# Output projection remainder: first token half moved into the filler tail, with re-planned tile slots, norm accumulators and early query products

A Trainium2 kernel in Tile, reviewed for correctness before it was run.

## The reference

~~~python
import jax, jax.numpy as jnp
from jax import lax
import numpy as np
D_MODEL = 1024
BATCH = 1
SEQ = 1024
DEPTH = 1
N_MEM = 256
D_MIX = D_MODEL
ML_HEADS = 4
ML_DH = D_MIX // 2 // ML_HEADS
ML_W = ML_HEADS * ML_DH
ML_CHUNK = 64
CONV_W = 4
FX_HEADS = 8
FX_DH = (D_MIX - ML_W) // FX_HEADS
FX_W = FX_HEADS * FX_DH
Q_BLOCK = 128
X_HEADS = 4
X_DH = D_MODEL // X_HEADS
D_FF = 4 * D_MODEL
EPS = 1e-6
IN_SIZES = (2 * ML_W, ML_W, ML_W, ML_HEADS, ML_HEADS, FX_W, FX_W, FX_W, FX_HEADS)
IN_COLS = 4 * ML_W + 2 * ML_HEADS + 3 * FX_W + FX_HEADS
kernel_name = "hymba_mlstm_fox_hybrid"
def rmsnorm(x, g):
    xf = x.astype(jnp.float32)
    y = xf * lax.rsqrt(jnp.mean(xf * xf, axis=-1, keepdims=True) + EPS)
    return (y * g.astype(jnp.float32)).astype(x.dtype)
def causal_conv(u, w, b):
    S = u.shape[1]
    up = jnp.pad(u, ((0, 0), (CONV_W - 1, 0), (0, 0)))
    out = b
    for j in range(CONV_W):
        out = out + up[:, j:j + S] * w[j]
    return out
def mlstm_chunkwise(q, k, v, ig, lf):
    B, S, H, dh = q.shape
    nc = S // ML_CHUNK
    k = k * (dh ** -0.5)
    def to_chunks(t):
        t = t.reshape((B, nc, ML_CHUNK) + t.shape[2:])
        return jnp.moveaxis(t, (1, 3), (0, 2))
    causal = jnp.tril(jnp.ones((ML_CHUNK, ML_CHUNK), dtype=bool))
    def body(carry, xs):
        C, n, m = carry
        qc, kc, vc, ic, fc = xs
        b = jnp.cumsum(fc, axis=-1)
        g = b[..., -1]
        dmat = b[..., :, None] - b[..., None, :] + ic[..., None, :]
        dmat = jnp.where(causal, dmat, -jnp.inf)
        m_inter = b + m[..., None]
        m_t = jnp.maximum(m_inter, jnp.max(dmat, axis=-1))
        scores = jnp.einsum('bhtd,bhsd->bhts', qc, kc) * jnp.exp(dmat - m_t[..., None])
        inter = jnp.exp(m_inter - m_t)
        num = (jnp.einsum('bhts,bhsd->bhtd', scores, vc)
               + inter[..., None] * jnp.einsum('bhed,bhtd->bhte', C, qc))
        den = scores.sum(-1) + inter * jnp.einsum('bhd,bhtd->bht', n, qc)
        h = num / jnp.maximum(jnp.abs(den), jnp.exp(-m_t))[..., None]
        a = g[..., None] - b + ic
        m_new = jnp.maximum(g + m, jnp.max(a, axis=-1))
        decay = jnp.exp(g + m - m_new)
        wa = jnp.exp(a - m_new[..., None])
        C_new = decay[..., None, None] * C + jnp.einsum('bhs,bhse,bhsd->bhed', wa, vc, kc)
        n_new = decay[..., None] * n + jnp.einsum('bhs,bhsd->bhd', wa, kc)
        return (C_new, n_new, m_new), h
    init = (jnp.zeros((B, H, dh, dh), jnp.float32), jnp.zeros((B, H, dh), jnp.float32),
            jnp.zeros((B, H), jnp.float32))
    _, hs = lax.scan(body, init, (to_chunks(q), to_chunks(k), to_chunks(v), to_chunks(ig), to_chunks(lf)))
    hs = jnp.moveaxis(hs, (0, 2), (1, 3))
    return hs.reshape(B, S, H, dh)
def forgetting_attention(q, k, v, lf):
    B, S, H, dh = q.shape
    nb = S // Q_BLOCK
    cT = jnp.cumsum(lf, axis=1).transpose(0, 2, 1)
    qb = q.reshape(B, nb, Q_BLOCK, H, dh).transpose(1, 0, 2, 3, 4)
    cb = cT.reshape(B, H, nb, Q_BLOCK).transpose(2, 0, 1, 3)
    kpos = jnp.arange(S)
    scale = dh ** -0.5
    def block(args):
        qi, ci, blk = args
        qpos = blk * Q_BLOCK + jnp.arange(Q_BLOCK)
        s = jnp.einsum('bqhd,bkhd->bhqk', qi, k, preferred_element_type=jnp.float32) * scale
        s = s + (ci[..., :, None] - cT[..., None, :])
        s = jnp.where(qpos[:, None] >= kpos[None, :], s, -jnp.inf)
        p = jax.nn.softmax(s, axis=-1)
        return jnp.einsum('bhqk,bkhd->bqhd', p.astype(v.dtype), v)
    out = lax.map(block, (qb, cb, jnp.arange(nb)))
    return out.transpose(1, 0, 2, 3, 4).reshape(B, S, H, dh)
def cross_attention(h, memn, w_q, w_kv, w_o):
    B, S, D = h.shape
    M = memn.shape[1]
    q = (h @ w_q).reshape(B, S, X_HEADS, X_DH)
    k, v = jnp.split(memn @ w_kv, 2, axis=-1)
    k = k.reshape(B, M, X_HEADS, X_DH)
    v = v.reshape(B, M, X_HEADS, X_DH)
    s = jnp.einsum('bqhd,bmhd->bhqm', q, k, preferred_element_type=jnp.float32) * (X_DH ** -0.5)
    p = jax.nn.softmax(s, axis=-1)
    o = jnp.einsum('bhqm,bmhd->bqhd', p.astype(v.dtype), v).reshape(B, S, D)
    return o @ w_o
def setup_inputs(seed: int = 0) -> dict:
    key = jax.random.key(seed)
    ks = jax.random.split(key, 24)
    f32 = jnp.float32
    def w(k, shape, fan_in):
        return jax.random.normal(k, shape, f32) * (fan_in ** -0.5)
    def gain(k, shape):
        return 1.0 + 0.1 * jax.random.normal(k, shape, f32)
    def small(k, shape):
        return 0.01 * jax.random.normal(k, shape, f32)
    return {
        "x": jax.random.normal(ks[0], (BATCH, SEQ, D_MODEL), f32),
        "mem": jax.random.normal(ks[1], (BATCH, N_MEM, D_MODEL), f32),
        "ln1": gain(ks[2], (DEPTH, D_MODEL)),
        "w_in": w(ks[3], (DEPTH, D_MODEL, IN_COLS), D_MODEL),
        "ml_conv_w": w(ks[4], (DEPTH, CONV_W, 2 * ML_W), CONV_W),
        "ml_conv_b": small(ks[5], (DEPTH, 2 * ML_W)),
        "ml_b_i": small(ks[6], (DEPTH, ML_HEADS)),
        "ml_b_f": 3.0 + 0.1 * jax.random.normal(ks[7], (DEPTH, ML_HEADS), f32),
        "ml_norm": gain(ks[8], (DEPTH, ML_W)),
        "fx_b_f": 3.0 + 0.1 * jax.random.normal(ks[9], (DEPTH, FX_HEADS), f32),
        "w_out": w(ks[10], (DEPTH, D_MIX, D_MODEL), D_MIX),
        "ln_x": gain(ks[11], (DEPTH, D_MODEL)),
        "ln_mem": gain(ks[12], (DEPTH, D_MODEL)),
        "w_xq": w(ks[13], (DEPTH, D_MODEL, D_MODEL), D_MODEL),
        "w_xkv": w(ks[14], (DEPTH, D_MODEL, 2 * D_MODEL), D_MODEL),
        "w_xo": w(ks[15], (DEPTH, D_MODEL, D_MODEL), D_MODEL),
        "ln2": gain(ks[16], (DEPTH, D_MODEL)),
        "w_ff1": w(ks[17], (DEPTH, D_MODEL, D_FF), D_MODEL),
        "w_ff2": w(ks[18], (DEPTH, D_FF, D_MODEL), D_FF),
        "ln_f": gain(ks[19], (D_MODEL,)),
    }
def reference(x, mem, ln1, w_in, ml_conv_w, ml_conv_b, ml_b_i, ml_b_f, ml_norm, fx_b_f, w_out,
              ln_x, ln_mem, w_xq, w_xkv, w_xo, ln2, w_ff1, w_ff2, ln_f):
    B, S, _ = x.shape
    splits = [int(v) for v in np.cumsum(IN_SIZES)[:-1]]
    for l in range(DEPTH):
        h = rmsnorm(x, ln1[l])
        z = h @ w_in[l]
        ml_qk, ml_v, ml_o, ml_i, ml_f, fx_q, fx_k, fx_v, fx_f = jnp.split(z, splits, axis=-1)
        ml_qk = jax.nn.silu(causal_conv(ml_qk, ml_conv_w[l], ml_conv_b[l]))
        mq, mk = jnp.split(ml_qk.astype(jnp.float32), 2, axis=-1)
        mq = mq.reshape(B, S, ML_HEADS, ML_DH)
        mk = mk.reshape(B, S, ML_HEADS, ML_DH)
        mv = ml_v.astype(jnp.float32).reshape(B, S, ML_HEADS, ML_DH)
        ig = ml_i.astype(jnp.float32) + ml_b_i[l].astype(jnp.float32)
        lf = jax.nn.log_sigmoid(ml_f.astype(jnp.float32) + ml_b_f[l].astype(jnp.float32))
        mh = mlstm_chunkwise(mq, mk, mv, ig, lf)
        mh = mh * lax.rsqrt(jnp.mean(mh * mh, axis=-1, keepdims=True) + EPS)
        mh = mh * ml_norm[l].astype(jnp.float32).reshape(ML_HEADS, ML_DH)
        ml_out = (mh.reshape(B, S, ML_W) * jax.nn.sigmoid(ml_o.astype(jnp.float32))).astype(x.dtype)
        fq = fx_q.reshape(B, S, FX_HEADS, FX_DH)
        fk = fx_k.reshape(B, S, FX_HEADS, FX_DH)
        fv = fx_v.reshape(B, S, FX_HEADS, FX_DH)
        flf = jax.nn.log_sigmoid(fx_f.astype(jnp.float32) + fx_b_f[l].astype(jnp.float32))
        fx_out = forgetting_attention(fq, fk, fv, flf).reshape(B, S, FX_W)
        x = x + jnp.concatenate([ml_out, fx_out], axis=-1) @ w_out[l]
        x = x + cross_attention(rmsnorm(x, ln_x[l]), rmsnorm(mem, ln_mem[l]), w_xq[l], w_xkv[l], w_xo[l])
        u = jax.nn.relu(rmsnorm(x, ln2[l]) @ w_ff1[l])
        x = x + (u * u) @ w_ff2[l]
    return rmsnorm(x, ln_f)
_drawn_inputs = setup_inputs
def setup_inputs(seed=0):
    import zlib
    import numpy as np
    out = dict(_drawn_inputs(seed))
    spreads = {}
    factors = {'ml_conv_b': 8.0,
     'ml_b_i': 64.0,
     'ml_b_f': 30.192,
     'fx_b_f': 31.696,
     'ln_x': 5.23,
     'ln_mem': 3.704}
    for name, (base, spread) in spreads.items():
        noise = np.random.default_rng([zlib.crc32(name.encode()), seed]).standard_normal(out[name].shape)
        drawn = base * np.exp(spread * noise) if base else spread * noise
        out[name] = __import__('jax').numpy.asarray(drawn.astype(out[name].dtype))
    for name, factor in factors.items():
        out[name] = (out[name] * factor).astype(out[name].dtype)
    return out
~~~

## The kernel before

This version passed the check below.

Parts that the change does not touch are left out, as marked.

~~~python
from contextlib import ExitStack, contextmanager
import numpy as np
import concourse.bass as bass
import concourse.tile as tile
from concourse import mybir
from concourse._compat import with_exitstack
F32 = mybir.dt.float32
F32R = mybir.dt.float32r
AF = mybir.ActivationFunctionType
ALU = mybir.AluOpType
PSUM = bass.MemoryType.PSUM
DRAM = bass.MemoryType.DRAM
COMPUTE = (mybir.EngineType.PE, mybir.EngineType.Activation, mybir.EngineType.DVE, mybir.EngineType.Pool)
P = 128
T = 1024
TH = 512
D = 1024
KT = D // P
NM = 256
MLH = 4
FXH = 8
FXD = 64
XH = 4
DFF = 4096
KX = 1
CA, CB = {0: (2, 2), 1: (1, 2), 2: (1, 4)}[KX]
EPS = 1e-6
BIG = 1e30
# ... lines 29 to 35 left out
def hybrid_layer(ctx: ExitStack, tc: tile.TileContext, a: dict, out: bass.AP):
    nc = tc.nc
    v, s, g = nc.vector, nc.scalar, nc.gpsimd
    pool = ctx.enter_context(tc.tile_pool(name="sb", bufs=1))
    psum = ctx.enter_context(tc.tile_pool(name="ps", bufs=1, space=PSUM))
    dram = ctx.enter_context(tc.tile_pool(name="dr", bufs=1, space=DRAM))
# ... lines 42 to 45 left out
    def sb(tag, shape, bufs, dt=F32):
        return pool.tile(shape, dt, tag=tag, name=name(tag), bufs=bufs)
    def act(dt=F32R):
        return sb("act", [P, 8, TH], 7, dt)
    def quarters(dt=F32):
        t = act(dt).rearrange("p (i a) b -> p i (a b)", i=4)
        return [t[:, i] for i in range(4)]
    BUFS = dict(a=1, b=2, c=2, d=2, e=2, f=2, p=2, y=1)
    def w4(shape=(P, 1024), dt=F32):
        t = sb("w4", [P, 1024], 5, dt)[: shape[0]]
        return t.rearrange("p (a b) -> p a b", b=shape[2]) if len(shape) == 3 else t
# ... lines 57 to 62 left out
    PBUFS = dict(sc=3, mm=1, m2=1, tp=2, ov=1)
    def ps_tile(tag):
        return psum.tile([P, 512], F32, tag=tag, name=name(tag), bufs=PBUFS[tag])
# ... lines 66 to 72 left out
    banks = ["mm", "tp", "m2", "tp"]
    def mm():
        tag = banks[turn[0] % len(banks)]
        turn[0] += 1
        return ps_tile(tag)
    def const(n, shape, dt=F32):
        return pool.tile(shape, dt, tag=n, name=n, bufs=1)
# ... lines 80 to 98 left out
    vec = const("vec", [P, a["vec"].shape[1]])
    def split(hi, lo, src, scale=None):
        if scale is None:
            s.activation(hi, src, AF.Copy)
# ... lines 103 to 109 left out
    def in_order(engines=COMPUTE):
# ... lines 111 to 114 left out
        for i in traced[start:]:
            if i.engine not in engines:
                continue
            if i.engine in last_of:
                tc.add_manual_dep(
# ... lines 120 to 124 left out
            last_of[i.engine] = i.name
    def rotate(*tags):
        spare[tags] = spare.get(tags, -1) + 1
        return w2(tags[spare[tags] % len(tags)])
    def weights(src, n=1024):
        return weight_parts(weight_load(src, n))
    last_raw = []
    def weight_load(src, n=1024):
        raw = sb("wr", [P, 1024], 2)[:, :n]
        last_raw[:] = [load(raw, src)]
        return raw
    def weight_parts(raw):
        n = raw.shape[1]
        hi = sb("wh", [P, 1024], 3, F32R)[:, :n]
        lo = sb("wl", [P, 1024], 3, F32R)[:, :n]
        split(hi, lo, raw)
        return hi, lo
    def mm3(ps, w, x, first, last, more=False):
        nc.tensor.matmul(ps, w[1], x[0], start=first, stop=False, skip_group_check=more)
        nc.tensor.matmul(ps, w[0], x[1], start=False, stop=False, skip_group_check=more)
        nc.tensor.matmul(ps, w[0], x[0], start=False, stop=last, skip_group_check=more)
    def both(pair, f):
        return f(pair[0]), f(pair[1])
    def rsqrt_guess(out_, sums, scale, n, over=None):
        var = col("var", n)
        if over is None:
# ... lines 151 to 170 left out
    def sum_cols(ps, src, n):
        for t in range(n):
            nc.tensor.matmul(ps[:, t : t + 1], src[:, t * P : (t + 1) * P], ones, start=True, stop=True)
    def square_sum(acc, x, first, by=s, add=v):
        sq = acc if first else w2("c")[:, : x.shape[-1]]
        if by is s:
# ... lines 177 to 179 left out
        if not first:
            add.tensor_tensor(out=acc, in0=sq, in1=acc, op=ALU.add)
    def rsqrt_sums(acc, r, nt, parts=1, bank=None, over=None, how=rsqrt_cols):
        ps = (bank or ov_)()
        for t in range(nt):
# ... lines 185 to 188 left out
    rowd = dram.tile([4, T], F32, name="rowd")
    def to_row(dst, cols, n, at, bank=None):
        ps = (bank or ov_)()
        nc.tensor.transpose(ps[:n, :P], cols, ident)
# ... lines 193 to 197 left out
    rcol = const("rcol", [P, 8])
    def proj(w, x, tiles, kn=KT, order=None, into=None):
        wv = both(w, lambda t: t.rearrange("p (k c) -> p k c", k=kn))
        for half, n in order or [(hf, n) for n in range(tiles) for hf in range(2)]:
# ... lines 202 to 205 left out
    VEC = {}
# ... lines 207 to 210 left out
    kxd = dram.tile([XH, P, 2, 2, NM], F32, name="kxd")
    vxd = dram.tile([XH, P, 2, 2, NM], F32, name="vxd")
    hmd = dram.tile([P, 2, KT, NM], F32, name="hmd")
# ... lines 214 to 262 left out
    GC = 16
    WV = 256 + GC
# ... lines 265 to 288 left out
    GW = 12
# ... lines 290 to 359 left out
    rows = dram.tile([MLH, T], F32, name="rows")
    left = dram.tile([MLH, TH], F32, name="left")
    gcol = const("gcol", [P, 8, MLH])
    emc = const("emc", [P, 8, MLH])
    decay = dram.tile([2, 2, GW, T], F32, name="decay")
# ... lines 365 to 462 left out
    mix = dram.tile([2, 2, P, KT, TH], F32, name="mix")
    facd = dram.tile([MLH, T], F32, name="facd")
# ... lines 465 to 532 left out
    fqk = dram.tile([2, 2, 4, P, T], F32, name="fqk")
# ... lines 534 to 542 left out
    fvd = dram.tile([FXH, P, 8, 2 * FXD], F32, name="fvd")
# ... lines 544 to 718 left out
    x1d = dram.tile([P, KT, TH], F32, name="x1d")
# ... lines 720 to 741 left out
    def key_unit(n):
        def run(ws):
            w = both(ws[0], lambda t: t.rearrange("p (k c) -> p k c", k=KT))
            ps = mm()
            for k in range(KT):
                mm3(ps[:, :NM], both(w, lambda t: t[:, k]), (hm[:, 0, k], hm[:, 1, k]), k == 0, k == KT - 1)
                yield 1.5, k == KT - 1, lambda: sink(ps)
        def sink(ps):
            t = rotate("p", "a").rearrange("p (e c) -> p e c", e=2)
            v.tensor_tensor(out=t[:, 1], in0=ps[:, :NM], in1=row_m, op=ALU.mult)
            def store():
# ... lines 753 to 756 left out
    def value_unit(hd):
        def run(ws):
            ws = [both(w, lambda t: t.rearrange("p (k c) -> p k c", k=4)) for w in ws]
            for t in range(2):
                ps = mm()[:, :NM]
                for k in range(KT):
                    x = (hm[:, 0, k, t * P : (t + 1) * P], hm[:, 1, k, t * P : (t + 1) * P])
                    mm3(ps, x, both(ws[k // 4], lambda z: z[:, k % 4]), k == 0, k == KT - 1)
                    yield 1.5, k == KT - 1, lambda: sink(t, ps)
        def sink(t, ps):
            o = rotate("p", "a").bitcast(F32R).rearrange("p (e c) -> p e c", e=2)
            split(o[:, 0], o[:, 1], ps, rcol_m[:, t : t + 1])
            load(vxd[hd, :, t], o.bitcast(F32))
        return [a["w_xv"][hd, i] for i in range(2)], run
    def out_unit(hf, n):
        def run(ws):
            x = kept[:, n]
            if hf:
                x = rotate("p", "b", "a", "p", "b")
                load(x, a["x"][:, n, TH:])
            w = both(ws[0], lambda t: t.rearrange("p (k c) -> p k c", k=MLH + KX))
            ps = mm()
            for k in range(MLH + KX):
                mm3(ps, both(w, lambda t: t[:, k]), mixes[hf][k], k == 0, k == MLH + KX - 1)
                yield 3.0, k == MLH + KX - 1, lambda: sink(x, ps)
        def sink(x, ps):
            v.tensor_tensor(out=x, in0=ps, in1=x, op=ALU.add)
# ... lines 784 to 789 left out
    units += [out_unit(hf, n) for hf in range(2) for n in range(KT)]
    sources = [(u, src) for u, (srcs, _) in enumerate(units) for src in srcs]
    raws_, cuts_, halves, asked, slots = [], {}, [0], [], [0]
    SETTLE = 4
    def raw_load():
        n = len(raws_)
        if n < len(sources):
            src = sources[n][1]
            raw = sb("wr", [P, 1024], 2)[:, : src.shape[-1]]
            last_raw[:] = [load(raw, src)]
            raws_.append(raw)
            asked.append(slots[0])
    def cut_half():
        n, e = divmod(halves[0], 2)
        raw = raws_[n]
        c = raw.shape[-1]
        if e == 0:
            cuts_.setdefault(sources[n][0], []).append(tuple(sb(t, [P, 1024], 3, F32R)[:, :c] for t in ("wh", "wl")))
        hi, lo = cuts_[sources[n][0]][-1]
        c = slice(e * c // 2, (e + 1) * c // 2)
        s.activation(hi[:, c], raw[:, c], AF.Copy)
        if e:
            v.tensor_tensor(out=lo[:, c], in0=raw[:, c], in1=hi[:, c].bitcast(F32), op=ALU.subtract)
        else:
            m = c.stop // 2
            for q in (slice(0, m), slice(m, c.stop)):
                g.tensor_tensor(out=lo[:, q], in0=raw[:, q], in1=hi[:, q].bitcast(F32), op=ALU.subtract)
        halves[0] += 1
        if e:
            raw_load()
    def cut_for(u, most=99):
        while most and halves[0] < 2 * len(sources) and sources[halves[0] // 2][0] <= u:
            cut_half()
            most -= 1
    now = [0]
    def filler():
        for u, (srcs, run) in enumerate(units):
            now[0] = u
            cut_for(u)
            yield from run(cuts_.pop(u))
    parts, steps_, fill = score_parts(), value_steps(), filler()
    scored, exped, adds, ended = [], [], [], []
    spent = [0.0]
    LAG, LEAD_ = 2, 13
    stores, topped = [], []
    def slot(values, until):
        with in_order(COMPUTE + (mybir.EngineType.SP,) * (values or not until)):
            todo_ = late[:]
            late.clear()
            closing = bool(ended)
            sums = []
            while ended:
                sums.append(fx_close(*ended[0]))
                hd, hf, _ = ended.pop(0)
                if hd % 2:
                    stores.append((hd, hf, True))
            x = next(steps_, None) if values else None
            if x:
                x.turn()
            mask()
            while adds and not closing and len(adds) >= (LAG if x else 1):
                y = adds.pop(0)
                y.add()
                if y.last:
# ... lines 854 to 868 left out
            while exped:
                exped.pop(0).scale()
            exped.extend(t for t, e in exps if e == len(t.parts) - 1)
            fx_step()
            part = next(parts, None)
            if part:
                part[0].score(part[1])
                scored.append(part)
            late.extend(filter(None, [f() for f in todo_]))
            if stores and stores[0][2]:
                stores[0] = (*stores[0][:2], False)
            elif stores:
                fx_store(*stores.pop(0)[:2])
            while spent[0] < until:
                step = next(fill, None)
                if step is None:
                    break
                spent[0] += step[0]
                if step[1]:
                    late.append(step[2])
                    break
            n, e = divmod(halves[0], 2)
            if until and n < len(sources) and slots[0] >= asked[n] + SETTLE and (e or sum(u >= now[0] for u, _ in sources[:n]) < 3):
                cut_half()
            slots[0] += 1
        return x
    fx_load(0)
    fx_load(1)
    while coming:
        fx_step()
    for i in range(LEAD_):
        slot(False, 0)
        if i in (1, 11):
            next(closing, None)
    token_major(a["w_fv"], fv_sink, between={4: lambda: next(closing, None)})
    hm = act().rearrange("p a b -> p (a b)").rearrange("p (e k c) -> p e k c", e=2, k=KT)
    kept = act(F32)
    coming.extend((kept[:, n : n + 2], a["x"][:, n : n + 2, :TH]) for n in range(0, KT, 2))
    operands = mix_ahead(0)
    for hd, more in ((2, operands[:4]), (3, operands[4:8]), (4, operands[8:])):
        extra[hd].extend(more)
    load(hm.bitcast(F32), hmd)
    banks[:] = ["mm", "m2"]
    raw_load()
    raw_load()
    RATE, DELAY = 3.6, 3
    n = 0
    while slot(True, max(n - DELAY, 0) * RATE):
        n += 1
        if n == 2:
            cut_for(0)
    while adds or late or ended or stores:
        n += 1
        slot(False, (n - DELAY) * RATE)
    for step in fill:
        n, e = divmod(halves[0], 2)
        if n < len(sources) and (e or sum(u >= now[0] for u, _ in sources[:n]) < 3):
            cut_half()
        if step[1]:
            (step[2]() or (lambda: None))()
    banks[:] = ["mm", "tp", "m2", "tp"]
    mix_fx = [rest_last(hf) for hf in range(2)]
    x1e = dram.tile([P, KT, TH], F32, name="x1e")
    one, two = (act(), act()), (act(), act())
    second_acc = [w2("b") for _ in range(2)]
    mix_done = []
    near, far = slice(0, 4), slice(4, 8)
    def flat2(t, k0):
        return t[:, k0 : k0 + 2].rearrange("p a b -> p (a b)")
    QR = {i: both(p_, lambda t: t[:, c]) for i, p_, c in ((1, one, near), (2, one, far), (5, two, near), (3, two, far))}
    def eight():
        t = w4(), w4()
        return [t[k // 2][:, k % 2 * TH : k % 2 * TH + TH] for k in range(4)], t
    (third_q, third_w), (fourth_q, fourth_w) = eight(), eight()
    def full_sink(n, hf, ps):
        t = rotate("p", "d", "e")
        gain = vec[:, VEC["ln_x"] + n :][:, 0:1]
        if hf:
            with tc.issue_after(last_raw[0].ins):
                load(t, x1d[:, n])
            v.tensor_tensor(out=t, in0=ps, in1=t, op=ALU.add)
        else:
            v.tensor_tensor(out=t, in0=ps, in1=kept[:, n], op=ALU.add)
        done = load((x1e, x1d)[hf][:, n], t)
        square_sum(second_acc[hf], t, n == 0, add=g)
        k = n % 4
        if hf == 0:
            s.activation(kept[:, n], t, AF.Copy, scale=gain)
            split(one[0][:, n], one[1][:, n], kept[:, n])
        elif n < 4:
            s.activation(third_q[k], t, AF.Copy, scale=gain)
            g.tensor_tensor(out=kept[:, k], in0=third_q[k], in1=kept[:, k], op=ALU.subtract)
            split(two[0][:, k], two[1][:, k], kept[:, k])
        else:
            split(two[0][:, n], two[1][:, n], t, gain)
            for x in (kept[:, k], third_q[k]):
                v.scalar_tensor_tensor(out=x, in0=t, scalar=gain, in1=x, op0=ALU.mult, op1=ALU.subtract)
            g.tensor_tensor(out=fourth_q[k], in0=kept[:, n], in1=kept[:, k], op=ALU.subtract)
        if hf == 1 and n == KT - 3:
            mix_done.append(done)
    def cut_right(i, xs_):
        t = act()
        QR[i] = t[:, near], t[:, far]
        for e in range(2):
            split(*both(QR[i], lambda z: z[:, 2 * e : 2 * e + 2].rearrange("p a b -> p (a b)")), xs_[e])
    def row_second(hf):
        at = slice(hf * TH, hf * TH + TH)
        to_row(row[:, at], rcol[:, 4 * hf : 4 * hf + 4], 4, rowd[2:3, at])
    raw_q, left_q = {}, {}
    def query_left(c, group):
        if group == 0:
            rs = [z4()[:, :1024] if c == 0 else sb("wr", [P, 1024], 2) for _ in range(2)]
            for e, r_ in enumerate(rs):
                load(r_, a["w_xq"][2 * c + e])
            raw_q[c] = rs
        r1, r2 = raw_q[c]
        a11, a12, a21, a22 = r1[:, :TH], r1[:, TH:], r2[:, :TH], r2[:, TH:]
        hi, lo = (sb(t, [P, 1024], 3, F32R) for t in ("wh", "wl"))
        split(hi, lo, r2 if group == 1 else r1)
        if group == 0:
            h22, l22 = (w2(t, dt=F32R) for t in ("ay", "ff", "bc", "bc")[c])
            split(h22, l22, a22)
            left_q[c, 4] = both((h22, l22), lambda t: t.rearrange("p (k c) -> p k c", k=4))
            for o, x, y, op in ((a11, a11, a21, ALU.subtract), (a21, a21, a22, ALU.add), (a22, a22, a11, ALU.subtract), (a12, a12, a22, ALU.subtract)):
                g.tensor_tensor(out=o, in0=x, in1=y, op=op)
        for e in range(2):
            left_q[c, ((1, 2), (5, 6), (7, 3))[group][e]] = both((hi, lo), lambda t: t[:, e * TH : e * TH + TH].rearrange("p (k c) -> p k c", k=4))
    qs_ = {}
    held_q = {}
    def query(c, i):
        u = held_q.setdefault(c, {})
        at_ = {1: "a", 2: "a", 5: "c", 3: "c", 6: "b", 7: "b", 4: "b"}[i]
        if i in (1, 5, 6):
            u[at_] = ps_tile({"a": ("sc", "sc", "mm", "mm"), "c": ("sc", "ov", "m2", "m2"), "b": ("mm", "m2", "sc", "sc")}[at_][c])
        ps = u[at_]
        l, r = left_q.pop((c, i)), QR[i]
        for k in range(4):
            mm3(ps, both(l, lambda t: t[:, k]), both(r, lambda t: t[:, k]), i in (1, 5, 6) and k == 0, k == 3, True)
        add = lambda o, x: v.tensor_tensor(out=o, in0=ps, in1=x, op=ALU.add)
        def sink(kk, hf, x):
            t = w4(dt=F32R)
            qs_[c, hf, kk] = t[:, :TH], t[:, TH:]
            split(t[:, :TH], t[:, TH:], x, 1.0 / 16.0)
        if i == 1:
            u["p"] = w2("p")
            s.activation(u["p"], ps, AF.Copy)
        elif i == 2:
            sink(0, 0, ps)
        elif i == 5:
            u["22"] = w2("e" if c < 2 else "f")
            add(u["22"], u["p"])
        elif i in (6, 3) and "12" not in u:
            u["12"] = w2("d" if c < 2 else "f")
            add(u["12"], u["p"])
        elif i in (6, 3):
            add(u["12"], u["12"])
            sink(0, 1, u["12"])
        elif i == 7:
            add(u["22"], u["22"])
            sink(1, 1, u["22"])
        elif i == 4:
            add(u["p"], u["p"])
            sink(1, 0, u["p"])
            del held_q[c]
    def out_rest():
        kn = KT - MLH - KX
        for n in range(KT):
            if n % CB == 0:
                w = both(weights(a["w_out_b"][n // CB], kn * CB * P), lambda t: t.rearrange("p (k c) -> p k c", k=kn))
            if n == KT - 3:
                query_left(0, 0)
            if n == KT - 1:
                query_left(1, 0)
                query(0, 1)
            at_ = n % CB * P
            for hf in range(2):
                ps = mm()
                for k in range(kn):
                    mm3(ps, both(w, lambda t: t[:, k, at_ : at_ + P]), mix_fx[hf][k], k == 0, k == kn - 1)
                full_sink(n, hf, ps)
    out_rest()
    osd = dram.tile([2, 2, P, KT, TH], F32, name="osd")
    kvs = {}
    def memory_load(hd, e, tag):
        x = w4(dt=F32R) if tag == "w4" else sb(tag, [P, 1024], 3, F32R)
        with tc.issue_after(mix_done[0].ins):
            load(x.bitcast(F32), (kxd, vxd)[e][hd].rearrange("p k e c -> p (k e c)"))
        kvs[hd, e] = x.rearrange("p (k e c) -> p e k c", e=2, k=2)
    def cross(hd, hf):
        kx = kvs[hd, 0]
        q = [qs_.pop((hd, hf, kk)) for kk in range(2)]
        pr = z4()[:, :T].rearrange("p (i c) -> p i c", i=4)
        den, rden, mxc = col("den", 4), col("rden", 4), col("mx", 4)
        sps = [sc().rearrange("p (i c) -> p i c", i=2) for _ in range(2)]
        for i in range(4):
            sp = sps[i // 2]
            for kk in range(2):
                mm3(sp[:, i % 2], both(q[kk], lambda z: z[:, i * P : (i + 1) * P]), (kx[:, 0, kk], kx[:, 1, kk]), kk == 0, kk == 1)
            if i % 2:
                v.tensor_reduce(out=mxc[:, i - 1 : i + 1], in_=sp, axis=mybir.AxisListType.X, op=ALU.max, negate=True)
                v.tensor_tensor(out=mxc[:, i - 1 : i + 1], in0=mxc[:, i - 1 : i + 1], in1=rcol[:, 4 * hf + i - 1 : 4 * hf + i + 1], op=ALU.mult)
        for i in range(4):
            s.activation(pr[:, i], sps[i // 2][:, i % 2], AF.Exp, bias=mxc[:, i : i + 1], scale=rcol[:, 4 * hf + i : 4 * hf + i + 1], accum_out=den[:, i : i + 1])
        v.reciprocal(rden, den)
        for i in range(4):
            g.tensor_scalar(out=pr[:, i], in0=pr[:, i], scalar1=rden[:, i : i + 1], scalar2=1.0, op0=ALU.mult, op1=ALU.mult)
        yield
        pts = [(w2("d", dt=F32R), w2("e", dt=F32R)) for _ in range(2)]
        for m in range(2):
            ps = tp()
            for i in range(4):
                nc.tensor.transpose(ps[:, i * P : (i + 1) * P], pr[:, i, m * P : (m + 1) * P], ident)
            split(*pts[m], ps)
        yield
        vx = kvs[hd, 1]
        for kk in range(2):
            n = 2 * hd + kk
            ov = ov_()
            for m in range(2):
                mm3(ov, both((vx[:, 0], vx[:, 1]), lambda z: z[:, m, kk * P : (kk + 1) * P]), pts[m], m == 0, m == 1)
            if hd < XH - 1:
                o = rotate("a", "y").bitcast(F32R), rotate("b", "c").bitcast(F32R)
            else:
                o = both(os_[hf], lambda t: t[:, n])
# ... lines 1093 to 1097 left out
    x2d = dram.tile([P, KT // 2, 2, 2, TH], F32, name="x2d")
    ys, free = [[], []], []
    def y_next(hf):
        if not free:
            n = len(ys[0]) + len(ys[1])
            if n < 10:
                x = w4()
                free.extend((x[:, :TH], x[:, TH:]))
            else:
                free.append(w2("def"[(n - 10) % 3]))
        ys[hf].append(free.pop(0))
    NB = 8
    ORDER = ("11", "t1", "t3", "t2", "21", "t4", "22")
    right = [dram.tile([7, P, 2, 2, TH], F32, name=f"right{b}") for b in range(NB - 1)]
    plain = dram.tile([4, P, 2, 2, TH], F32, name="plain")
    cycle = ("sc", "mm", "tp", "sc", "m2", "tp", "sc", "ov")
    def bank():
        turn[0] += 1
        return ps_tile(cycle[turn[0] % 8])
    def sub(out_, x, y, by=v):
        by.tensor_tensor(out=out_, in0=x, in1=y, op=ALU.subtract)
    def h_tile():
        t = act()
        return t[:, 0:4], t[:, 4:8]
    H = {}
    def raw_pair(p_, n0, n1):
        raws = [sb("wr", [P, 1024], 2) if p_ % 2 else z4()[:, :1024] for _ in range(2)]
        for raw, n in zip(raws, (n0, n1)):
            load(raw, a["w_ff1"][n])
        return raws
    todo = [(b, k, 4 * b + k, 4 * b + 2 + k) for b in range(NB) for k in range(2)]
    cuts = {}
    def left_up(p_, group):
# ... lines 1131 to 1133 left out
        x11, x12, x21, x22 = r1[:, :TH], r1[:, TH:], r2[:, :TH], r2[:, TH:]
        hi, lo = (sb(t, [P, 1024], 3, F32R) for t in ("wh", "wl"))
        if group < 2:
            split(hi, lo, (r1, r2)[group])
        else:
            for c, x in ((slice(0, TH), x12), (slice(TH, 2 * TH), thirds.pop(p_))):
                split(hi[:, c], lo[:, c], x)
        if group == 0:
# ... lines 1142 to 1155 left out
    RIGHTS = {1: "11", 2: "21", 5: "t1", 6: "t2", 3: "22", 7: "t3", 4: "t4"}
    NP = len(todo)
# ... lines 1158 to 1162 left out
    GROUP = {1: 0, 2: 0, 5: 1, 6: 1, 7: 2, 3: 2}
# ... lines 1164 to 1168 left out
    LEAD = 5
    def prepare(at):
        while prep and first[prep[0]] <= at + LEAD:
            left_up(*prep.pop(0))
    def cut_h(c, hf, ks=range(4)):
        k0 = 4 if c in ("21", "22", "t4") else 0
# ... lines 1175 to 1179 left out
    def xo_sink(n, hf, ps):
# ... lines 1181 to 1184 left out
        if n == 0:
            accs.append(w2("b"))
        square_sum(accs[hf], t, n == 0)
        y_next(hf)
        v.scalar_tensor_tensor(out=ys[hf][n], in0=t, scalar=vec[:, VEC["ln2"] + n : VEC["ln2"] + n + 1], in1=row[:, hf * TH : hf * TH + TH], op0=ALU.mult, op1=ALU.mult)
    def norm_factors(hf):
        ps = bank()
        sum_cols(ps[:, 0:4], accs[hf], 4)
        c = slice(4 * hf, 4 * hf + 4)
        v.tensor_scalar(out=inv[:, c], in0=ps[:, 0:4], scalar1=1.0 / D, scalar2=EPS, op0=ALU.mult, op1=ALU.add)
        for _ in range(2):
            v.tensor_tensor(out=inv[:, c], in0=inv[:, c], in1=rcol[:, c], op=ALU.mult)
    def first_close(n, ps):
        xo_sink(n, 0, ps)
        c = "21" if n > 3 else "11"
        if n % 4 == 0:
            H[c] = h_tile()
        cut_h(c, 0, (n % 4,))
    def first_half(n):
        for _, _, ps in proj(weights(a["w_xo"][n]), os_, 1, order=[(0, 0)]):
            first_close(n, ps)
    os_ = []
    def os_load(hf, ks):
        if len(os_) == hf:
            os_.append((act(), act()))
        for e in range(2):
            load(os_[hf][e][:, ks].bitcast(F32), osd[hf, e, :, ks])
    begun_xo = []
    def begin_xo(n):
        w = both(weights(a["w_xo"][n]), lambda t: t.rearrange("p (k c) -> p k c", k=KT))
        ps = ps_tile(("mm", "m2", "sc")[n])
        part_xo(w, ps, range(6))
        begun_xo.append((w, ps))
    def part_xo(w, ps, ks):
        for k in ks:
            mm3(ps, both(w, lambda t: t[:, k]), both(os_[0], lambda t: t[:, k]), k == 0, k == KT - 1)
    def end_xo(n):
        part_xo(*begun_xo[n], range(6, KT))
        first_close(n, begun_xo[n][1])
    C = lambda *x: [(query, x_) for x_ in x]
    L = lambda c, i: (query_left, (c, i))
    parts_x = {}
    def X(hd, hf):
        def run():
            next(parts_x.setdefault((hd, hf), cross(hd, hf)))
        return run, ()
    O = lambda f, *x: (f, x)
    K = lambda hd, e, tag: O(memory_load, hd, e, tag)
    plan = [
        *C((1, 1), (0, 2)), O(cut_right, 6, [flat2(kept, 0), flat2(kept, 2)]), O(cut_right, 7, third_w), *C((1, 2)), L(0, 1), O(rsqrt_sums, second_acc[0], rcol[:, 0:4], 4),
        *C((0, 5)), L(1, 1), O(cut_right, 4, fourth_w), *C((1, 5)), L(0, 2), O(rsqrt_sums, second_acc[1], rcol[:, 4:8], 4), *C((0, 6)), K(0, 0, "wh"), *C((1, 6), (0, 3)), K(0, 1, "wl"), *C((0, 7)), L(1, 2), *C((0, 4)),
        X(0, 1), *C((1, 3)), L(2, 0), *C((1, 7)), X(0, 0), X(0, 1), *C((1, 4)), X(0, 1), L(2, 1), K(1, 0, "wh"), K(1, 1, "wl"), *C((2, 1)), X(0, 0), X(1, 1), L(2, 2), *C((2, 5)), X(0, 0),
        O(row_second, 0), *C((2, 2)), X(1, 1), X(1, 0), *C((2, 6)), L(3, 0), X(1, 1), *C((2, 3)), X(1, 0), O(row_second, 1), K(2, 0, "wh"), K(2, 1, "wl"), *C((2, 7)), L(3, 1), X(1, 0), *C((2, 4), (3, 1)),
        X(2, 1), L(3, 2), *C((3, 2)), O(os_load, 0, slice(0, 4)), *C((3, 5)), X(2, 1), X(2, 0), *C((3, 3)), O(os_load, 1, slice(0, 4)), K(3, 0, "w4"), X(2, 1), *C((3, 6)), X(2, 0), *C((3, 7)), X(2, 0),
        O(os_load, 0, slice(4, 6)), *C((3, 4)), X(3, 1), K(3, 1, "w4"), O(begin_xo, 0), X(3, 0), O(os_load, 1, slice(4, 6)), O(begin_xo, 1), X(3, 1), O(begin_xo, 2), X(3, 0), X(3, 1), X(3, 0),
        O(end_xo, 0), O(end_xo, 1), O(end_xo, 2),
    ]
    for f, x in plan:
        f(*x)
    for c in parts_x.values():
        for _ in c:
            pass
    for n in range(3, KT):
        first_half(n)
    H.update({c: h_tile() for c in ("t1", "t2")})
    for n in range(KT):
        w = weights(a["w_xo"][n])
        if n == 1:
            norm_factors(0)
        if n in (1, 7):
            left_up(*prep.pop(0))
        for _, _, ps in proj(w, os_, 1, order=[(1, 0)]):
            xo_sink(n, 1, ps)
        k = n % 4
        sub(ys[0][k], ys[1][n], ys[0][k])
        cut_h("t2" if n > 3 else "t1", 0, (k,))
    H.update({c: h_tile() for c in ("22", "t3", "t4")})
    parts = [[ys[hf][4 * i + k] for k in range(4)] for i in range(2) for hf in range(2)]
    def third(k):
        y12, y22 = parts[1][k], parts[3][k]
        sub(y12, y22, y12)
        cut_h("t3", 1, (k,))
    def fourth(k):
        y11, y21 = parts[0][k], parts[2][k]
        sub(y21, y21, y11)
        cut_h("t4", 0, (k,))
    rest = [lambda k=k: cut_h("22", 1, (k,)) for k in range(4)] + [lambda k=k: third(k) for k in range(4)] + [lambda k=k: fourth(k) for k in range(4)]
    def squared(x, y):
        s.activation(x, y, AF.Relu)
        s.activation(x, x, AF.Square)
    unused = []
    class Pair:
        def __init__(self, p_):
# ... lines 1278 to 1281 left out
        def run(self, i, l):
            r = H[RIGHTS[i]]
            at_ = {1: "a", 2: "a", 5: "c", 3: "c", 6: "b", 7: "b", 4: "b"}[i]
            if i in (1, 5, 6):
                setattr(self, at_, bank())
            ps = getattr(self, at_)
            for k in range(4):
                mm3(ps, both(l, lambda t: t[:, k]), both(r, lambda t: t[:, k]), i in (1, 5, 6) and k == 0, k == 3, True)
            u = self.u
            if i == 1:
                self.p1 = w2("p") if self.p_ > 1 else row[:, TH * (self.p_ % 2) :][:, :TH]
                s.activation(self.p1, ps, AF.Copy)
            elif i == 2:
                u["11"] = rotate("a", "y") if self.p_ > 1 else w2("p")
                squared(u["11"], ps)
            elif i == 5:
                if self.p_ == NP - 1:
                    u["22"] = unused.pop()
                else:
                    t = w4()
                    u["22"], self.t1 = t[:, :TH], t[:, TH:]
                    if self.p_ == NP - 2:
                        unused.append(self.t1)
                self.add(u["22"], ps, self.p1)
            elif i in (6, 3):
                if "12" not in u:
                    u["12"] = w2("f")
                    self.add(u["12"], ps, self.p1)
                else:
                    self.add(u["12"], ps, u["12"])
                    squared(u["12"], u["12"])
            elif i == 7:
                self.add(u["22"], ps, u["22"])
                squared(u["22"], u["22"])
            elif i == 4:
                u["21"] = self.p1
                self.add(u["21"], ps, u["21"])
# ... lines 1319 to 1324 left out
    def put_right(b, k, pair, last):
        u, t1, t = pair.u, pair.t1, pair.t
        u11, u12, u22 = (u[c] for c in ("11", "12", "22"))
        to = lambda c: [right[b][ORDER.index(c), :, p_, k] for p_ in range(2)]
        def one():
            sub(t1, u12, u11)
            load(to("11")[1], u11)
        def two():
            x = w4()
            t[2], t[4] = x[:, :TH], x[:, TH:]
            sub(t[2], u22, t1)
# ... lines 1336 to 1340 left out
        if last:
            return [four, lambda: put(to("t2"), t[2]), lambda: put(to("t4"), t[4])]
        return [one, two, lambda: put(to("t3"), u12), lambda: put(to("22"), u22)]
    def put_plain(k, pair):
        f = lambda i, hf: lambda: put([plain[2 * i + k, :, p_, hf] for p_ in range(2)], pair.u[f"{i + 1}{hf + 1}"])
        return [f(i, hf) for hf in range(2) for i in range(2)]
    after = [None]
    def left(src):
        q = sb("wr", [P, 1024], 2)
# ... lines 1350 to 1353 left out
        s1, s2, s3, s4 = (sums[:, i] for i in range(4))
        for o, x, y, op in ((s1, q21, q22, ALU.add), (s2, s1, q11, ALU.subtract), (s3, q11, q21, ALU.subtract), (s4, s2, q12, ALU.subtract)):
            g.tensor_tensor(out=o, in0=x, in1=y, op=op)
        hq, lq = (w4(dt=F32R)[:, :768].rearrange("p (q c) -> p q c", q=3) for _ in range(2))
        split(hq, lq, q[:, 1:])
        hs, ls = (sb(t, [P, 1024], 3, F32R).rearrange("p (q c) -> p q c", q=4) for t in ("wh", "wl"))
        split(hs, ls, sums)
        f = lambda hi, lo, i: both((hi, lo), lambda t: t[:, i].rearrange("p (k c) -> p k c", k=2))
# ... lines 1362 to 1364 left out
    def stretch(n):
        x = x2d[:, n // 2, n % 2].rearrange("p h c -> p (h c)")
        if not held:
            held.append(w4())
            load(held[0], x)
        else:
            t = held.pop()
            v.tensor_tensor(out=t, in0=t, in1=row, op=ALU.mult)
            load(x, t)
    turn[0] = 1
    pairs = {}
    later = []
    for at, (p_, i) in enumerate(jobs):
        prepare(at)
        for _ in range(2 if at < 2 else 1):
            if rest and at:
                rest.pop(0)()
        if at == 6:
            norm_factors(1)
        if at == 30:
            to_row(row, inv, 8, rowd[3:4], bank)
        if at > 33 and at % 8 in (2, 1) and stretches:
            stretch(stretches[0])
            if at % 8 == 1:
                stretches.pop(0)
        if at == len(jobs) - 3:
            lefts = left(a["w_ff2q"][0, 0])
        for _ in range(2 if len(later) > 5 else 1):
            if later:
                later.pop(0)()
        pair = pairs.setdefault(p_, Pair(p_))
        pair.run(i, cuts.pop((p_, i)))
        b, k = todo[p_][:2]
        if i in (7, 4) and b < NB - 1:
            later += put_right(b, k, pair, i == 4)
        elif i == 4:
            later += put_plain(k, pair)
        if i == 4:
# ... lines 1403 to 1405 left out
    SEVEN = (1, 5, 7, 6, 2, 4, 3)
    def rights(b, at):
        t = act()
        n = min(2, 7 - at)
        for e in range(n):
# ... lines 1411 to 1574 left out
def kernel(**inputs):
# ... lines 1576 to 1579 left out
    aps = {n: nc.dram_tensor(n, x.shape, mybir.dt.from_np(x.dtype), kind="ExternalInput").ap() for n, x in arrays.items()}
    out = nc.dram_tensor("out", [P, KT, T], F32, kind="ExternalOutput").ap()
# ... lines 1582 to 1587 left out
~~~

## The change

The second part of the mixer output projection used to run after the filler units had drained, alternating the two token halves. It now runs the first half's groups between the last filler units, then the second half, so that the tensor engine has independent work while weights are cut and sums are evacuated. To make room, the raw `w_out_b` weights go to `w4` slots, the second norm's square sums go to the two halves of `row`, the `two` tiles are first written only after the first half, and the fourth right operand is formed late in `cut_fourth`. The first three query products move in between the second half's tiles.

~~~diff
--- before.py
+++ after.py
@@ -919,39 +919,33 @@
             cut_for(0)
     while adds or late or ended or stores:
         n += 1
         slot(False, (n - DELAY) * RATE)
-    for step in fill:
-        n, e = divmod(halves[0], 2)
-        if n < len(sources) and (e or sum(u >= now[0] for u, _ in sources[:n]) < 3):
-            cut_half()
-        if step[1]:
-            (step[2]() or (lambda: None))()
     banks[:] = ["mm", "tp", "m2", "tp"]
     mix_fx = [rest_last(hf) for hf in range(2)]
     x1e = dram.tile([P, KT, TH], F32, name="x1e")
-    one, two = (act(), act()), (act(), act())
-    second_acc = [w2("b") for _ in range(2)]
+    one, two = (act(), act()), []
+    second_acc = [row[:, :TH], row[:, TH:]]
     mix_done = []
     near, far = slice(0, 4), slice(4, 8)
     def flat2(t, k0):
         return t[:, k0 : k0 + 2].rearrange("p a b -> p (a b)")
-    QR = {i: both(p_, lambda t: t[:, c]) for i, p_, c in ((1, one, near), (2, one, far), (5, two, near), (3, two, far))}
+    QR = {i: both(p_, lambda t: t[:, c]) for i, p_, c in ((1, one, near), (2, one, far))}
     def eight():
         t = w4(), w4()
         return [t[k // 2][:, k % 2 * TH : k % 2 * TH + TH] for k in range(4)], t
-    (third_q, third_w), (fourth_q, fourth_w) = eight(), eight()
+    third_q, third_w = eight()
     def full_sink(n, hf, ps):
-        t = rotate("p", "d", "e")
+        t = rotate("d", "e", "b") if hf else rotate("d", "e")
         gain = vec[:, VEC["ln_x"] + n :][:, 0:1]
         if hf:
             with tc.issue_after(last_raw[0].ins):
                 load(t, x1d[:, n])
             v.tensor_tensor(out=t, in0=ps, in1=t, op=ALU.add)
         else:
             v.tensor_tensor(out=t, in0=ps, in1=kept[:, n], op=ALU.add)
         done = load((x1e, x1d)[hf][:, n], t)
-        square_sum(second_acc[hf], t, n == 0, add=g)
+        square_sum(second_acc[hf], t, n == 0)
         k = n % 4
         if hf == 0:
             s.activation(kept[:, n], t, AF.Copy, scale=gain)
             split(one[0][:, n], one[1][:, n], kept[:, n])
@@ -962,16 +956,20 @@
         else:
             split(two[0][:, n], two[1][:, n], t, gain)
             for x in (kept[:, k], third_q[k]):
                 v.scalar_tensor_tensor(out=x, in0=t, scalar=gain, in1=x, op0=ALU.mult, op1=ALU.subtract)
-            g.tensor_tensor(out=fourth_q[k], in0=kept[:, n], in1=kept[:, k], op=ALU.subtract)
         if hf == 1 and n == KT - 3:
             mix_done.append(done)
     def cut_right(i, xs_):
         t = act()
         QR[i] = t[:, near], t[:, far]
         for e in range(2):
             split(*both(QR[i], lambda z: z[:, 2 * e : 2 * e + 2].rearrange("p a b -> p (a b)")), xs_[e])
+    def cut_fourth():
+        xs, ws = eight()
+        for e in range(2):
+            g.tensor_tensor(out=ws[e], in0=flat2(kept, 4 + 2 * e), in1=flat2(kept, 2 * e), op=ALU.subtract)
+        cut_right(4, ws)
     def row_second(hf):
         at = slice(hf * TH, hf * TH + TH)
         to_row(row[:, at], rcol[:, 4 * hf : 4 * hf + 4], 4, rowd[2:3, at])
     raw_q, left_q = {}, {}
@@ -1029,25 +1027,51 @@
         elif i == 4:
             add(u["p"], u["p"])
             sink(1, 0, u["p"])
             del held_q[c]
-    def out_rest():
-        kn = KT - MLH - KX
-        for n in range(KT):
-            if n % CB == 0:
-                w = both(weights(a["w_out_b"][n // CB], kn * CB * P), lambda t: t.rearrange("p (k c) -> p k c", k=kn))
-            if n == KT - 3:
-                query_left(0, 0)
-            if n == KT - 1:
-                query_left(1, 0)
-                query(0, 1)
-            at_ = n % CB * P
-            for hf in range(2):
-                ps = mm()
-                for k in range(kn):
-                    mm3(ps, both(w, lambda t: t[:, k, at_ : at_ + P]), mix_fx[hf][k], k == 0, k == kn - 1)
-                full_sink(n, hf, ps)
-    out_rest()
+    kn = KT - MLH - KX
+    def rest_weights(j):
+        raw = w4()[:, : kn * CB * P]
+        last_raw[:] = [load(raw, a["w_out_b"][j])]
+        return both(weight_parts(raw), lambda t: t.rearrange("p (k c) -> p k c", k=kn))
+    def rest_tile(w, n, hf):
+        ps = mm()
+        for k in range(kn):
+            mm3(ps, both(w, lambda t: t[:, k, n % CB * P : n % CB * P + P]), mix_fx[hf][k], k == 0, k == kn - 1)
+        full_sink(n, hf, ps)
+    groups = list(range(KT // CB))
+    over, w_b = 0, None
+    for step in fill:
+        n, e = divmod(halves[0], 2)
+        if n < len(sources) and (e or sum(u >= now[0] for u, _ in sources[:n]) < (2 if over else 3)):
+            cut_half()
+        if step[1]:
+            (step[2]() or (lambda: None))()
+            over += 1
+            if w_b:
+                for e in range(CB):
+                    rest_tile(w_b, groups[0] * CB + e, 0)
+                groups.pop(0)
+            w_b = rest_weights(groups[0]) if groups and over > 1 else None
+    for j in groups:
+        w_b = w_b or rest_weights(j)
+        for e in range(CB):
+            rest_tile(w_b, j * CB + e, 0)
+        w_b = None
+    rsqrt_sums(second_acc[0], rcol[:, 0:4], 4)
+    two[:] = act(), act()
+    QR.update({i: both(two, lambda t: t[:, c]) for i, c in ((5, near), (3, far))})
+    query_left(0, 0)
+    for j in range(KT // CB):
+        w_b = rest_weights(j)
+        for e in range(CB):
+            if e and j == 3:
+                query(0, 2)
+            elif e and j:
+                query(j - 1, 1)
+            rest_tile(w_b, j * CB + e, 1)
+        if j == 0:
+            query_left(1, 0)
     osd = dram.tile([2, 2, P, KT, TH], F32, name="osd")
     kvs = {}
     def memory_load(hd, e, tag):
         x = w4(dt=F32R) if tag == "w4" else sb(tag, [P, 1024], 3, F32R)
@@ -1230,10 +1254,10 @@
         return run, ()
     O = lambda f, *x: (f, x)
     K = lambda hd, e, tag: O(memory_load, hd, e, tag)
     plan = [
-        *C((1, 1), (0, 2)), O(cut_right, 6, [flat2(kept, 0), flat2(kept, 2)]), O(cut_right, 7, third_w), *C((1, 2)), L(0, 1), O(rsqrt_sums, second_acc[0], rcol[:, 0:4], 4),
-        *C((0, 5)), L(1, 1), O(cut_right, 4, fourth_w), *C((1, 5)), L(0, 2), O(rsqrt_sums, second_acc[1], rcol[:, 4:8], 4), *C((0, 6)), K(0, 0, "wh"), *C((1, 6), (0, 3)), K(0, 1, "wl"), *C((0, 7)), L(1, 2), *C((0, 4)),
+        O(cut_right, 6, [flat2(kept, 0), flat2(kept, 2)]), O(cut_right, 7, third_w), *C((1, 2)), L(0, 1),
+        *C((0, 5)), L(1, 1), O(cut_fourth), *C((1, 5)), L(0, 2), O(rsqrt_sums, second_acc[1], rcol[:, 4:8], 4), *C((0, 6)), K(0, 0, "wh"), *C((1, 6), (0, 3)), K(0, 1, "wl"), *C((0, 7)), L(1, 2), *C((0, 4)),
         X(0, 1), *C((1, 3)), L(2, 0), *C((1, 7)), X(0, 0), X(0, 1), *C((1, 4)), X(0, 1), L(2, 1), K(1, 0, "wh"), K(1, 1, "wl"), *C((2, 1)), X(0, 0), X(1, 1), L(2, 2), *C((2, 5)), X(0, 0),
         O(row_second, 0), *C((2, 2)), X(1, 1), X(1, 0), *C((2, 6)), L(3, 0), X(1, 1), *C((2, 3)), X(1, 0), O(row_second, 1), K(2, 0, "wh"), K(2, 1, "wl"), *C((2, 7)), L(3, 1), X(1, 0), *C((2, 4), (3, 1)),
         X(2, 1), L(3, 2), *C((3, 2)), O(os_load, 0, slice(0, 4)), *C((3, 5)), X(2, 1), X(2, 0), *C((3, 3)), O(os_load, 1, slice(0, 4)), K(3, 0, "w4"), X(2, 1), *C((3, 6)), X(2, 0), *C((3, 7)), X(2, 0),
         O(os_load, 0, slice(4, 6)), *C((3, 4)), X(3, 1), K(3, 1, "w4"), O(begin_xo, 0), X(3, 0), O(os_load, 1, slice(4, 6)), O(begin_xo, 1), X(3, 1), O(begin_xo, 2), X(3, 0), X(3, 1), X(3, 0),
~~~

## The check

The check is the build for the chip, then a run in the instruction-level simulator with its race detector on. The run must end, and the outputs must be finite and agree with the reference within bounds. The ways it can end:

A. it passes
B. a data race: two accesses to the same memory (SBUF, PSUM or DRAM) that nothing orders, a PSUM bank conflict among them
C. a semaphore race: a wait that different increments can meet, or an increment or clear that is not ordered with a wait and can change what the wait sees
D. deadlock or hang: instructions wait on each other for ever, whether the build finds the cycle, the simulator stops, or the run times out
E. NaN or inf turns up in an output or on the way
F. wrong values: finite, but they differ from the reference by more than the check allows
G. a read of memory that was never written or still holds another tile's data, or an access out of bounds
H. the build refuses the kernel: no space, an operand or instruction that the hardware rules do not allow, or a check of the builder such as low-precision accumulation
I. the chip stops the program with an error

## The review, before the run

Slot supply is the first risk, because several tags now hold tiles across the filler tail. A build deadlock over slots needs a first write whose slot is held by a tile that only later, dependent code releases.

**`wh`/`wl`, 3 slots.**
- The tail starts with at most three cut units: a, a+1, a+2. After the first sink `over` is 1 and the limit becomes 2, so nothing new starts during a+1.
- At `over == 2`, `rest_weights` takes a slot while only a+2 is still needed. During a+2 the count is 1, so a+3 starts. That makes a+2, a+3 and `w_b`: three.
- In the second half, `query_left(0, 0)` and `query_left(1, 0)` hold two and `w_b` cycles through the third. `query(0, 2)` and `query(1, 2)` free them before `L(0, 1)` and `L(1, 1)`. This fits exactly.

**`w4`, 5 slots.** The filler units use none. In the second half there are two `third_w`, one raw (two with overlap) and `qs_[0, 0, 0]`, at most five. At `cut_fourth`, `cut_right(7, third_w)` has already read the third pair, so two query tiles plus two new ones make four. By `(0, 4)` the count is five, as before.

**`act`, 7 slots.**
- In the tail: `kept`, `one` (2), the operands of the remaining `out_unit(1, n)`, and `mix_fx`. The old code fitted `kept`, `one`, `two` and `mix_fx`, so `mix_fx` needs at most two. That leaves two for the unit operands.
- If those operands took more, only the `split(one...)` writes would wait. No filler unit depends on them.
- `two` comes after the fill. At `cut_right(4, ws)` there are `one` 2, `two` 2, QR6 and QR7. Both reads of `kept` precede the first write of QR4, so seven suffice.

**PSUM.** `query(0, 1)` and `query(1, 1)` hold two of three `sc` banks while `mm()` cycles mm/tp/m2. No other `sc` tile appears before `(0, 2)`. The second `rsqrt_sums` meets the `ov` bank of `query(1, 5)` in the same order as in the version that passed. `query(1, 3)` does not depend on it, so the scheduler can run ahead.

**`w2` tags.** `full_sink` leaves `p`, which the two early queries hold. `b` is free for the rotation because the accumulators left it. `a`, `y` and `ff` are taken only after the last out unit. `d` and `e` are free before `query(0, 5)`.

**`row` as accumulator.** `n == 0` overwrites each half, so old contents do not enter. `rsqrt_sums` reads each half before `row_second` rewrites it. The key units' use of `row_m` lies earlier. `rcol[:, 0:4]` is produced earlier than before, but its next consumer is still the cross attention.

**Order of residuals.** `rest_tile(w, n, 0)` needs `out_unit(0, n)` to have updated `kept[:, n]`. The filler costs about 432 units at 3.6 per slot. With roughly 96 value slots the tail starts among the second-half units. Even a tail starting at `out_unit(0, 2)` would keep the order. `x1d` is read only after the fill has ended.

**Algebra.** After the second half, `kept[:, k]` is X22 − X12 + X11 and `kept[:, 4 + k]` is X21. `cut_fourth` therefore gives the same operand as the removed `fourth_q`. `cut_right(6)` only reads `kept`.

**Small points.**
- `two[:] = act(), act()` precedes its first use.
- `left_q` has (0,1), (0,2) and (1,1) before the early queries, and of those three the plan drops (1,1) and (0,2), the two it held.
- Raw weights are 768 columns wide, as before.
- `mix_done` is still set at n = 5.
- `issue_after` edges still point forwards.
- The subtractions of `cut_fourth` run on GpSimd with SBUF operands only.

The least trusted place is the `act` count in the tail, because `rest_ahead` and `mix_ahead` are not shown. The other is the filler's position when the tail begins.

A 0.77, B 0.02, C 0.01, D 0.10, E 0.01, F 0.04, G 0.02, H 0.02, I 0.01

Forecast: A

## The result

The version passed the check. It also gave the right result on a Trainium2 chip.

## An earlier try

An earlier version of this change deadlocked:

~~~text
DeadlockException: Deadlock detected!
Tile z4_1313_7086 (needed by I-7088, InstDMACopy from kernel.py::980) is waiting for a slot of tag 'z4' of pool 'sb' (bufs=2); all of that tag's slots are held by z4_1109_6144, z4_1312_7085.
Tile wr_1260_6806 (needed by I-6807, InstDMACopy from kernel.py::134) is waiting for a slot of tag 'wr' of pool 'sb' (bufs=2); all of that tag's slots are held by wr_1246_6730, wr_1257_6776.
If the tiles on a line above must be live at the same time, raise bufs= for their tag or give some of them another tag.
  line 1603, in kernel: with tile.TileContext(nc, schedule_with_timeline_sim=True) as tc:
~~~

From that version to this one:

~~~diff
--- before.py
+++ after.py
@@ -1024,19 +1024,21 @@
         elif i == 7:
             add(u["22"], u["22"])
             sink(1, 1, u["22"])
         elif i == 4:
             add(u["p"], u["p"])
             sink(1, 0, u["p"])
             del held_q[c]
     kn = KT - MLH - KX
     def rest_weights(j):
-        return both(weights(a["w_out_b"][j], kn * CB * P), lambda t: t.rearrange("p (k c) -> p k c", k=kn))
+        raw = w4()[:, : kn * CB * P]
+        last_raw[:] = [load(raw, a["w_out_b"][j])]
+        return both(weight_parts(raw), lambda t: t.rearrange("p (k c) -> p k c", k=kn))
     def rest_tile(w, n, hf):
         ps = mm()
         for k in range(kn):
             mm3(ps, both(w, lambda t: t[:, k, n % CB * P : n % CB * P + P]), mix_fx[hf][k], k == 0, k == kn - 1)
         full_sink(n, hf, ps)
     groups = list(range(KT // CB))
     over, w_b = 0, None
     for step in fill:
         n, e = divmod(halves[0], 2)
@@ -1049,18 +1051,19 @@
                 for e in range(CB):
                     rest_tile(w_b, groups[0] * CB + e, 0)
                 groups.pop(0)
             w_b = rest_weights(groups[0]) if groups and over > 1 else None
     for j in groups:
         w_b = w_b or rest_weights(j)
         for e in range(CB):
             rest_tile(w_b, j * CB + e, 0)
         w_b = None
+    rsqrt_sums(second_acc[0], rcol[:, 0:4], 4)
     two[:] = act(), act()
     QR.update({i: both(two, lambda t: t[:, c]) for i, c in ((5, near), (3, far))})
     query_left(0, 0)
     for j in range(KT // CB):
         w_b = rest_weights(j)
         for e in range(CB):
             if e and j == 3:
                 query(0, 2)
             elif e and j:
~~~

## Which parts matter

Each of these was run through the same check:

- the change without its part at lines 923 to 928 (from `for step in fill:`) of the kernel before: passed the check
- the change without its part at lines 942 to 944 (from `(third_q, third_w), (fourth_q, fourth_w) = eight(), eight()`) of the kernel before: deadlocked ("DeadlockException: Deadlock detected! / Tile r_p_1368_7356 (needed by I-7357, InstDMACopy from kernel.py::942) is waiting for a slot of tag 'r_p' of pool 'sb' (bufs=2); all of that tag's slots are held by r_p_1345_7218, r_p_1356_7281. / Tile wr_1409_7612 (needed by I-7614, InstDMACopy from kernel.py::980) is waiting for a slot of tag 'wr' of pool 'sb' (bufs=2); all of that tag's slots are held by wr_1332_7162, wr_1408_7611.")

## Why

**The `p` slots decide most.** `query(0, 1)` and `query(1, 1)` now run between second-half tiles, and each does `u["p"] = w2("p")`. The last reader of that tile is `sink(1, 0, u["p"])` in `query(c, 4)`, just after `add(u["p"], u["p"])`. Tag `r_p` has two slots, so after `query(1, 1)` both are held.

In the passing version `full_sink` asks for `rotate("d", "e", "b")` in the second half and never needs `p`. The run that kept lines 942 to 944 shows the alternative. It kept `rotate("p", "d", "e")`, and an `r_p` tile for `load(t, x1d[:, n])` found both slots held.

The cycle can be counted. `CB` is 2, so `query(0, 1)` stands before n = 3 and `query(1, 1)` before n = 5. The waiter stands after both, at n = 5 to 7. It is n = 7 if that tag triple was not rotated earlier.

Each of those sinks updates `kept[:, k]`. `cut_fourth` reads `kept`, and `query(c, 4)` needs the `QR[4]` that `cut_fourth` makes. So the release of `p` needs the tile that waits for `p`.

The second line of that message stands later in code order, at a `query_left` raw load, and follows from the first. The kept `fourth` tiles are never written in that variant, so they take no slot.

Taking the square sums out of `b` leaves both its slots to the rotation. `row` replaces them: `n == 0` overwrites each half, and `rsqrt_sums` reads each half before `row_second` rewrites it.

**The `wr` slots decide the earlier try.** It loaded `w_out_b` through `weights`, so through `wr` with two slots. `cut_half` calls `raw_load` after each finished cut, which keeps two raws loaded ahead while sources remain.

A `rest_weights` call in the filler tail then needs a slot held by a raw whose cut stands later in code. That cut's `wh`/`wl` tiles come after the ones of `w_b`, which need the blocked load. This gives a cycle.

`raw = w4()[:, : kn * CB * P]` breaks it, because the printed filler code takes no `w4`. The same message also names `z4`; that waiter, in `query_left`, stands later in code. What keeps `z4_1109_6144` held is not shown.

**The first-half norm.** The same step added `rsqrt_sums(second_acc[0], rcol[:, 0:4], 4)`, which the plan no longer contains. Without it, `row_second(0)` and the cross attention would use whatever `rcol[:, 0:4]` held before. Not run apart from the deadlock.

**Interleaving.** The run that drained `fill` first, as before, passed. Correctness therefore does not rest on mixing filler and rest tiles. That mixing adds slot pressure on `wh` and `wl`, which the limit `(2 if over else 3)` answers; dropping the limit alone was not run.

**Algebra.** Moving the subtraction into `cut_fourth` keeps the operand: `kept[:, 4 + k]` minus the final `kept[:, k]`, as in the removed line.

**Not settled.** The `act` count in the tail depends on `rest_ahead` and `mix_ahead`, which are left out. The pass shows that it fits, not by how much. No timings are shown.

## On a chip

The version also gave the right result on a Trainium2 chip, so nothing shown remains open for correctness on that run. Other runs rest on Tile's ordering of each bank: the Trainium skill, in "PSUM — Partial Sum Buffer", says the hardware does not arbitrate between engines on one bank and quadrant, and that wrong reads can occur near the edge of an overlap without an error.

## The review in hindsight

The forecast was right. The sentence "`full_sink` leaves `p`, which the two early queries hold" names the place that the left-out run proved decisive. The review stated it without working out the cycle through `kept`, `cut_fourth` and `query(c, 4)`, which would have shown that the tag change is required.

One real gap: it gave no count for `wr` or `z4`, the two tags named in the earlier deadlock. Until the sources run out, `raw_load` keeps two raws loaded ahead, so `wr` could not also serve the `rest_weights` load that waits in that message. The line `raw = w4()[:, : kn * CB * P]` was counted for its cost in `w4`, not for what it avoids.

It called `act` the least trusted place. That held, and the printed code does not settle its margin.

## What to carry to other kernels

When work is hoisted between iterations of an existing loop, list each tile it keeps live and find its last reader. If that reader depends on a later iteration, check that any tile of that tag needed by the iterations up to that one finds a slot that the hoisted tiles leave free; here `p` with two slots deadlocked in the run where the loop still used it. Do the same for a prefetch queue: if its loads already fill every slot of a tag and their consumers stand later in code, a new load in that tag can close a cycle. In a deadlock message with several lines, start with the waiter that stands first in code.
